# Transformer trunk: gated feed-forwards, differential attention and retention, with RMS norms

A Trainium2 kernel in Tile, and a series of changes to it. Each change is traced through the code, then its result is given.

The kernel runs two layers over 256 tokens: a gated feed-forward block, a mixer (differential attention, then retention) and a second feed-forward block, each preceded by an RMS norm and followed by a residual add. `Weights` streams weights from HBM on SP into tag `raw` (six slots); `round` copies a float32r `hi` on ACT and `remain` writes the residue `lo` on DVE, with four slots each for `hi` and `lo`, so that matmuls run as split products. `Flow` is a build-time clock that interleaves generator tasks and so fixes the order in which the code emits instructions. `lend` takes mixer outputs (`oT`, `mT`) from tag `raw`, and `give_back` returns the count once the output projection has moved past them. Data dependences and slots are tracked automatically, and `keep_order` adds an order in code sequence for the engines it is given.

## The inputs

The reference program's inputs, by name, type and shape:

~~~text
x: float32 [1, 256, 1024]
ffn1_norm: float32 [2, 1024]
ffn1_w_in: float32 [2, 1024, 5632]
ffn1_w_out: float32 [2, 2816, 1024]
mix_norm: float32 [2, 1024]
ffn2_norm: float32 [2, 1024]
ffn2_w_in: float32 [2, 1024, 5632]
ffn2_w_out: float32 [2, 2816, 1024]
da_w_in: float32 [1, 1024, 3072]
da_q_gain: float32 [1, 64]
da_k_gain: float32 [1, 64]
da_lambda: float32 [1, 4, 64]
da_subln: float32 [1, 128]
da_w_out: float32 [1, 1024, 1024]
rt_w_in: float32 [1, 1024, 6144]
rt_subln: float32 [1, 4, 512]
rt_w_out: float32 [1, 2048, 1024]
sg_w_in: float32 [0, 1024, 6144]
sg_v_gain: float32 [0, 3072]
sg_w_s: float32 [0, 8, 128, 128]
sg_b_s: float32 [0, 8, 128]
sg_w_out: float32 [0, 3072, 1024]
lr_w_in: float32 [0, 1024, 3072]
lr_conv_w: float32 [0, 4, 1536]
lr_conv_b: float32 [0, 1536]
lr_w_a: float32 [0, 12, 128, 128]
lr_b_a: float32 [0, 1536]
lr_w_x: float32 [0, 12, 128, 128]
lr_b_x: float32 [0, 1536]
lr_lambda: float32 [0, 1536]
lr_w_out: float32 [0, 1536, 1024]
~~~

## The kernel

This version passes the check below.

~~~python
import math
from contextlib import ExitStack
import numpy as np
import concourse.bass as bass
import concourse.tile as tile
from concourse import mybir
from concourse.masks import make_identity
from concourse._compat import with_exitstack
F32 = mybir.dt.float32
F32R = mybir.dt.float32r
BF16 = mybir.dt.bfloat16
AF = mybir.ActivationFunctionType
ALU = mybir.AluOpType
AX = mybir.AxisListType
P = 128
D = 1024
T = 256
NT = T // P
KD = D // P
FF = 2816
EPS = 1e-6
DA_H = 8
DH = 64
RT_H = 4
DV = 512
LAM_INIT = 0.8 - 0.6 * math.exp(0.0)
FAR = 1e30
ROOT_D = 32.0
TAIL = 2
C_DIST = 0
C_DEC = 384
C_END = C_DEC + RT_H * 384
def constants():
    c = np.zeros((P, C_END), np.float32)
    p = np.arange(P)[:, None]
    k = np.arange(T)[None, :]
    for off, n, q0 in ((0, P, 0), (P, T, P)):
        d = (q0 + p) - k[:, :n]
        c[:, C_DIST + off : C_DIST + off + n] = np.where(d >= 0, d, FAR)
    for h in range(RT_H):
        log_g = math.log(1.0 - 2.0 ** (-5.0 - h))
        d = k - p
        dec = np.where(d >= 0, np.exp(np.maximum(d, 0) * log_g), 0.0) / 16.0
        at = C_DEC + h * 384
        c[:, at : at + T] = dec
        c[:, at + T : at + 384] = dec[:, :P]
    return c
class Flow:
    SOON = 300
    def __init__(self):
        self.now, self.tasks, self.n = 0.0, [], 0
        self.urgent, self.idle = 0, lambda: None
        self.free = {"DVE": 0.0, "ACT": 0.0}
    def spawn(self, gen):
        task = {"gen": gen, "due": self.now, "done": False, "n": self.n}
        self.n += 1
        self.tasks.append(task)
        self.step(task)
        return task
    def step(self, task):
        try:
            task["due"] = self.now + next(task["gen"])
        except StopIteration:
            task["done"] = True
            self.tasks.remove(task)
    def tick(self, ns):
        self.now += ns
        while due := [t for t in self.tasks if t["due"] <= self.now]:
            self.step(min(due, key=lambda t: (t["due"], t["n"])))
        if not self.urgent:
            self.idle()
    def wait(self, until):
        while self.now < until:
            self.tick(min(200, until - self.now))
    def join(self, *tasks):
        for task in tasks:
            while not task["done"]:
                self.step(task)
    def charge(self, engine, ns):
        self.free[engine] = max(self.now, self.free[engine]) + ns
    def behind(self, engine, until):
        self.free[engine] = max(self.free[engine], until)
    def soon(self, at, by=0):
        return at <= self.now + self.SOON + by
class Timed:
    def __init__(self, flow, key, engine, fixed, each):
        self.flow, self.key, self.engine, self.fixed, self.each = flow, key, engine, fixed, each
    def __getattr__(self, name):
        issue = getattr(self.engine, name)
        def call(*args, **kw):
            n = max(math.prod(x.shape[1:]) for x in args if hasattr(x, "shape"))
            self.flow.charge(self.key, self.fixed + self.each * n)
            return issue(*args, **kw)
        return call
class Weights:
    RAW, PARTS = 6, 4
    def __init__(self, nc, vec, sca, pool, flow):
        self.nc, self.vec, self.sca, self.pool, self.flow = nc, vec, sca, pool, flow
        self.loads, self.specs = [], []
        self.raws, self.ready, self.parts, self.ends = [], [], [], []
        self.live = self.taken = self.freed = self.lent = 0
        self.landed = 0.0
        self.todo, self.rounded = [], []
        flow.idle = self.paced
    def add(self, src, shape, pieces=1, then=None):
        self.loads.append((src, shape, pieces, then))
        return len(self.loads) - 1
    def part(self, raw, pieces=1, first=None, then=None, frees=None):
        self.specs.append((raw, pieces, first, then, (raw,) if frees is None else frees))
    def cols(self, w, c0, n, k0=0, nk=KD, pieces=1):
        src = w[k0 * P : (k0 + nk) * P, c0 : c0 + n].rearrange("(k p) c -> p k c", p=P)
        self.part(self.add([src], [nk, n], pieces), pieces)
    def pair(self, w, c0, c1, n, k0, nk, pieces=1, then=None):
        src = [
            w[k0 * P : (k0 + nk) * P, c : c + n].rearrange("(k p) c -> p k c", p=P) for c in (c0, c1)
        ]
        return self.add(src, [nk, 2 * n], pieces, then)
    def rows(self, w, k0):
        src = w[k0 * P : (k0 + 2) * P, :].rearrange("(k p) c -> p k c", p=P)
        self.part(self.add([src], [2, w.shape[1]]))
    def seven(self, w, ci, cj, n):
        b22 = self.pair(w, *cj, n, 4, 4)
        b12 = self.pair(w, *cj, n, 0, 4, then=(b22 + 1, b22))
        b11 = self.pair(w, *ci, n, 0, 4)
        b21 = self.pair(w, *ci, n, 4, 4)
        self.part(b11, then=(b11, b12), frees=())
        yield
        self.part(b12, frees=())
        yield
        self.part(b21, frees=())
        yield
        self.part(b11, frees=())
        yield
        self.part(b12, first=(b12, b11, b21, ALU.add), frees=(b12, b21))
        yield
        self.part(b11, first=(b11, b11, b22, ALU.subtract))
        yield
        self.part(b22)
        yield
    def load(self, most=1000):
        while len(self.raws) < min(len(self.loads), most) and self.live < self.RAW - self.lent:
            i = len(self.raws)
            parts, shape, pieces, then = self.loads[i]
            raw = self.pool.tile([P] + shape, F32, tag="raw", name=f"raw{i}", bufs=self.RAW)
            n = shape[0] // pieces
            c = shape[-1] // len(parts)
            for k in range(0, shape[0], n):
                for j, part in enumerate(parts):
                    self.nc.sync.dma_start(
                        raw[:, k : k + n, j * c : (j + 1) * c], part[:, k : k + n, :]
                    )
            self.landed = max(self.landed, self.flow.now + 2000) + 1.5 * math.prod(shape)
            self.raws.append(raw)
            self.ready.append(self.landed)
            self.live += 1
            if then:
                self.dma_sum(*then)
    def dma_sum(self, to, by):
        self.nc.gpsimd.dma_start(self.raws[to], self.raws[by], accum_op=ALU.add)
        self.ready[to] = max(self.ready[to], self.ready[by], self.flow.now) + 9000
    def lend(self, name, dtype, shape):
        self.lent += 1
        return self.pool.tile([P] + shape, dtype, tag="raw", name=name, bufs=self.RAW)
    def give_back(self):
        self.lent -= 1
    def haste(self):
        return 2000 * max(0, 3 - (len(self.parts) - len(self.rounded) - self.taken))
    def can_round(self, forced=False):
        if self.todo:
            return True
        i = len(self.parts)
        if i >= min(len(self.specs), self.freed + self.PARTS):
            return False
        self.load()
        raw, _, first, _, _ = self.specs[i]
        need = [raw] if first is None else [raw, *first[1:3]]
        if max(need) >= len(self.raws):
            return False
        return forced or (
            all(self.flow.soon(self.ready[n]) for n in need)
            and (first is None or self.flow.soon(self.flow.free["DVE"], self.haste()))
        )
    def round(self):
        flow = self.flow
        if not self.todo:
            i = len(self.parts)
            raw, pieces, first, _, _ = self.specs[i]
            if first is not None:
                to, a, b, op = first
                flow.behind("DVE", max(self.ready[a], self.ready[b]))
                self.vec.tensor_tensor(self.raws[to], self.raws[a], self.raws[b], op)
                self.ready[to] = flow.free["DVE"]
            shape = self.loads[raw][1]
            hi = self.pool.tile([P] + shape, F32R, tag="hi", name=f"hi{i}", bufs=self.PARTS)
            lo = self.pool.tile([P] + shape, F32R, tag="lo", name=f"lo{i}", bufs=self.PARTS)
            n = shape[0] // pieces
            self.todo = [(i, slice(k, k + n)) for k in range(0, shape[0], n)]
            self.parts.append((hi, lo))
            self.ends.append(0)
        i, ks = self.todo.pop(0)
        raw = self.specs[i][0]
        flow.behind("ACT", self.ready[raw])
        self.sca.copy(self.parts[i][0][:, ks, :], self.raws[raw][:, ks, :])
        self.rounded.append((i, ks, not self.todo, flow.free["ACT"]))
    def remain(self):
        i, ks, last, end = self.rounded.pop(0)
        hi, lo = self.parts[i]
        raw, _, _, then, frees = self.specs[i]
        self.flow.behind("DVE", end)
        self.vec.tensor_tensor(
            lo[:, ks, :], self.raws[raw][:, ks, :], hi[:, ks, :], ALU.subtract
        )
        if last:
            self.ends[i] = self.flow.free["DVE"]
            if then:
                self.ready[then[0]] = max(self.ready[then[0]], self.ends[i])
                self.dma_sum(*then)
            for raw in frees:
                self.raws[raw] = None
                self.live -= 1
            self.load()
    def paced(self):
        flow = self.flow
        while True:
            by = self.haste()
            if self.rounded and flow.soon(self.rounded[0][3]) and flow.soon(flow.free["DVE"], by):
                self.remain()
            elif len(self.rounded) < 2 and flow.soon(flow.free["ACT"], by) and self.can_round():
                self.round()
            else:
                return
    def take(self):
        i = self.taken
        while len(self.ends) <= i or not self.ends[i]:
            if len(self.parts) > i and not (self.todo and self.todo[0][0] == i):
                self.remain()
            else:
                assert self.can_round(True)
                self.round()
        self.taken += 1
        self.flow.wait(self.ends[i] - 400)
        return self.parts[i]
    def free(self, n=1):
        self.freed += n
def issued(tc):
    return tc.nc.cur_bb.bb.instructions
def keep_order(tc, start, *engines):
    before = {}
    dep = mybir.DependencyInfo(mybir.DependencyClass.NoSync, mybir.DependencyReason.DATA)
    for ins in issued(tc)[start:]:
        if engines and ins.engine not in engines:
            continue
        if ins.engine in before:
            tc.add_manual_dep(ins, before[ins.engine], dep, reason="order")
        before[ins.engine] = ins.name
@with_exitstack
def trunk_kernel(ctx: ExitStack, tc: tile.TileContext, io, out: bass.AP):
    nc = tc.nc
    const = ctx.enter_context(tc.tile_pool(name="const", bufs=1))
    wpool = ctx.enter_context(tc.tile_pool(name="wpool", bufs=4))
    act = ctx.enter_context(tc.tile_pool(name="act", bufs=1))
    blkp = ctx.enter_context(tc.tile_pool(name="blkp", bufs=9))
    work = ctx.enter_context(tc.tile_pool(name="work", bufs=2))
    small = ctx.enter_context(tc.tile_pool(name="small", bufs=4))
    psum = ctx.enter_context(tc.tile_pool(name="psum", bufs=8, space=bass.MemoryType.PSUM))
    flow = Flow()
    vec = Timed(flow, "DVE", nc.vector, 160, 1.04)
    sca = Timed(flow, "ACT", nc.scalar, 190, 0.85)
    wts = Weights(nc, vec, sca, wpool, flow)
    def bank(name):
        return psum.tile([P, 512], F32, tag="ps", name=name)
    def blk(name, dtype, shape):
        return blkp.tile([P] + shape, dtype, tag="blk", name=name)
    h = [act.tile([P, D], F32, tag=f"h{t}", name=f"h{t}") for t in range(NT)]
    def load_x(t):
        for n in range(2):
            ns = slice(n * 512, (n + 1) * 512)
            nc.sync.dma_start(h[t][:, ns], io["x"][0, t * P : (t + 1) * P, ns])
    g_row = blk("g_row", F32, [D])[0:1, :]
    nc.sync.dma_start(g_row, io["ffn1_norm"][0:1, :])
    load_x(0)
    ident = const.tile([P, P], F32, name="ident")
    make_identity(nc, ident)
    half = const.tile([P, 8], F32, name="half")
    vec.memset(half, -0.5)
    ones = const.tile([1, P], F32, name="ones")
    vec.memset(ones, 1.0)
    PAIRS = {"a": (2, 3), "b": (5, 6), "c": (8, 9)}
    ITEMS = (
        "u0 u1 a a o0 a a o1 a u4 a o2 a b b o3 b b o4 b u7 b o5 b c c o6 c c o7 c c u10 c o8"
    ).split()
    def plan_ffn(w_in, w_out):
        first = not wts.specs
        cols = lambda j: (j * 256, FF + j * 256)
        pairs = {p: wts.seven(w_in, cols(i), cols(j), 256) for p, (i, j) in PAIRS.items()}
        for item in ITEMS:
            if item in pairs:
                next(pairs[item])
                continue
            j = int(item[1:])
            if item[0] == "u":
                for i in range(2):
                    pieces = (4, 2)[i] if first and j == 0 else 1
                    wts.part(wts.pair(w_in, *cols(j), 256, 4 * i, 4, pieces), pieces)
            else:
                wts.rows(w_out, 2 * j)
        for c in range(FF // 256 - TAIL, FF // 256):
            wts.rows(w_out, 2 * c)
    def plan_tokens(w, c0):
        for i in range(2):
            wts.cols(w, c0, 512, 4 * i, 4)
    plan_ffn(io["ffn1_w_in"][0], io["ffn1_w_out"][0])
    w = io["da_w_in"][0]
    for c0 in (0, D, 512, D + 512, 2 * D, 2 * D + 512):
        plan_tokens(w, c0)
    for c in range(KD // 2):
        wts.rows(io["da_w_out"][0], 2 * c)
    plan_ffn(io["ffn2_w_in"][0], io["ffn2_w_out"][0])
    plan_ffn(io["ffn1_w_in"][1], io["ffn1_w_out"][1])
    w = io["rt_w_in"][0]
    for hd in range(RT_H):
        plan_tokens(w, 2 * D + hd * DV)
        wts.cols(w, hd * 256, 256)
        wts.cols(w, D + hd * 256, 256)
        plan_tokens(w, 2 * D + RT_H * DV + hd * DV)
    for c in range(RT_H * DV // 256):
        wts.rows(io["rt_w_out"][0], 2 * c)
    plan_ffn(io["ffn2_w_in"][1], io["ffn2_w_out"][1])
    def mm(ps, lhsT, rhs, start, stop, more=False):
        nc.tensor.matmul(ps, lhsT=lhsT, rhs=rhs, start=start, stop=stop, skip_group_check=more)
        flow.tick(7 + rhs.free_size() / 2.4 if lhsT.dtype == F32R else 7 + rhs.free_size() / 0.6)
    xn = [None]
    def mm_tokens(ps, t, part, k0, nk, first, last):
        hi, lo = part
        for k in range(nk):
            xh = xn[0][:, k0 + k, t * P : (t + 1) * P]
            xl = xn[0][:, k0 + k, T + t * P : T + (t + 1) * P]
            mm(ps, xh, hi[:, k, :], first and k == 0, False)
            mm(ps, xl, hi[:, k, :], False, False)
            mm(ps, xh, lo[:, k, :], False, last and k == nk - 1)
    def mm_product(ps, left, part, more=False):
        hi, lo = part
        for k in range(KD // 2):
            lh, ll = left(k)
            mm(ps, lh, hi[:, k, :], k == 0 and not more, False, more)
            mm(ps, ll, hi[:, k, :], False, False, more)
            mm(ps, lh, lo[:, k, :], False, k == KD // 2 - 1, more)
        wts.free()
    def mm_cols(ps, part, c):
        hi, lo = part
        cs = slice(c * P, (c + 1) * P)
        for k in range(KD):
            both = [
                (ps, hi[:, k, cs], xn[0][:, k, :], k == 0, k == KD - 1),
                (ps[:, :T], lo[:, k, cs], xn[0][:, k, :T], False, False),
            ]
            for args in reversed(both) if k == KD - 1 else both:
                mm(*args)
    def transposes(name, src, n):
        pt = bank(name)
        for j in range(n):
            nc.tensor.transpose(pt[:, j * P : (j + 1) * P], src[:, j * P : (j + 1) * P], ident)
        flow.now += 115 * n
        return pt
    def proj_tokens(each, before=(None, None)):
        ws = [wts.take() for _ in range(2)]
        for t in range(NT):
            if before[t] is not None:
                flow.join(before[t])
            ps = bank(f"pj{flow.n}_{t}")
            for i, part in enumerate(ws):
                mm_tokens(ps, t, part, 4 * i, 4, i == 0, i == 1)
                if t == NT - 1:
                    wts.free()
            each(t, ps)
    def split_to(hi, lo, src):
        sca.copy(hi, src)
        flow.behind("DVE", flow.free["ACT"])
        vec.tensor_tensor(lo, src, hi, ALU.subtract)
    def sum_halves(out_ap, ps, name):
        rest = work.tile([P, T], F32, tag="hh", name=f"rest_{name}", bufs=4)
        sca.copy(rest, ps[:, T:])
        flow.behind("DVE", flow.free["ACT"])
        vec.tensor_tensor(out_ap, ps[:, :T], rest, ALU.add)
    def load_gain(src, scale=1.0, n=D, tag="gain"):
        g = work.tile([P, n], F32, tag=tag, name=f"g{flow.n}_{src.tensor.name}", bufs=1)
        nc.sync.dma_start(g, src.partition_broadcast(P))
        if scale != 1.0:
            vec.tensor_scalar_mul(g, g, scale)
        return g
    ssp = {}
    def square_half(t, n, name):
        if n == 0:
            ssp[t] = small.tile([P, 2], F32, tag=f"ssp{t}", name=f"ssp_{name}{t}", bufs=2)
        junk = work.tile([P, 512], BF16, tag="junk", name=f"junk_{name}{t}{n}", bufs=1)
        sca.activation(
            junk,
            h[t][:, n * 512 : (n + 1) * 512],
            AF.Square,
            scale=1.0 / ROOT_D,
            accum_out=ssp[t][:, n : n + 1],
        )
    def inv_rms(ss_ap, n, name):
        r = small.tile([P, n], F32, tag=f"r{n}", name=f"r_{name}")
        nc.gpsimd.tensor_tensor(r, ss_ap, half[:, :n], ALU.pow)
        return r
    def new_xn(name):
        return act.tile([P, KD, 2 * T], F32R, tag="xn", name=f"xn_{name}")
    xs = {}
    def norm_transpose(t, dst, gain, name, sums=None):
        v = small.tile([P, 1], F32, tag="ssv", name=f"v_{name}{t}")
        vec.tensor_scalar(v, ssp[t][:, 0:1], ssp[t][:, 1:2], EPS, ALU.add, ALU.add)
        r = inv_rms(v, 1, f"{name}{t}")
        x = xs[t] = blk(f"xs_{name}{t}", F32, [2, 512])
        for n in range(2):
            sl = slice(n * 512, (n + 1) * 512)
            vec.scalar_tensor_tensor(x[:, n, :], h[t][:, sl], r, gain[n], ALU.mult, ALU.mult)
        yield 3200
        for n in range(2):
            pt = transposes(f"pt_{name}{t}{n}", x[:, n, :], 4)
            split_to(
                dst[:, n * 4 : n * 4 + 4, t * P : (t + 1) * P],
                dst[:, n * 4 : n * 4 + 4, T + t * P : T + (t + 1) * P],
                pt.rearrange("p (k c) -> p k c", c=P),
            )
            if n == 0:
                yield 600
        if t == NT - 1:
            flow.urgent -= 1
            if sums is not None:
                sums.append(flow.spawn(sums_transpose(sums, name)))
    def sums_transpose(sums, name):
        x0, x1 = xs[0], xs[1]
        yield 500
        ab = blk(f"ab_{name}", F32, [2, 512])
        cd = blk(f"cd_{name}", F32, [2, 512])
        vec.tensor_tensor(ab[:, 0, :], x1[:, 1, :], x1[:, 0, :], ALU.subtract)
        vec.scalar_tensor_tensor(
            ab[:, 1, :], ab[:, 0, :], -1.0, x0[:, 0, :], ALU.mult, ALU.subtract
        )
        vec.tensor_tensor(cd[:, 0, :], x0[:, 0, :], x1[:, 0, :], ALU.subtract)
        vec.scalar_tensor_tensor(
            cd[:, 1, :], x0[:, 1, :], -1.0, ab[:, 1, :], ALU.mult, ALU.subtract
        )
        for i, src in ((2, cd), (1, ab), (0, ab), (3, cd)):
            yield max(1000, flow.free["DVE"] - flow.now + 500)
            pt = transposes(f"ps_{name}{i}", src[:, i % 2, :], 4)
            s = blk(f"sum_{name}{i}", F32R, [2, 4, P])
            split_to(s[:, 0], s[:, 1], pt.rearrange("p (k c) -> p k c", c=P))
            sums[i] = s
    class OutProj:
        def __init__(self, nk, src, coef, name, gain, last=False, sums=None):
            self.nk, self.src, self.coef, self.name = nk, src, coef, name
            self.gain, self.last, self.sums = gain, last, sums
            self.ys = None
        def mms(self, t, c0, n, c, part):
            hi, lo = part
            y = self.ys[t, c0 // 512][:, c0 % 512 : c0 % 512 + n]
            for k in range(2):
                kk = 2 * c + k
                ah, al = self.src(kk)
                ah, al = ah[:, t * P : (t + 1) * P], al[:, t * P : (t + 1) * P]
                cs = slice(c0, c0 + n)
                more = self.last and (t, c0 // 512) == (NT - 1, 1)
                mm(y, ah, hi[:, k, cs], kk == 0, False, more)
                mm(y, al, hi[:, k, cs], False, False, more)
                mm(y, ah, lo[:, k, cs], False, kk == self.nk - 1, more)
        def chunk(self, c):
            if self.ys is None:
                self.ys = {
                    (t, i): bank(f"y_{self.name}{t}{i}") for t in range(NT) for i in range(2)
                }
            part = wts.take()
            for t in range(NT):
                for i in range(2):
                    self.mms(t, i * 512, 512, c, part)
            wts.free()
        def finish(self):
            name, last = self.name, self.last
            pieces = [[(0, 512), (512, 512)] for _ in range(NT)]
            if last:
                pieces[-1][1:] = [(512, 256), (768, 256)]
            tails = [wts.take() for _ in range(TAIL)]
            tasks = []
            if not last:
                xn[0] = new_xn(name)
            for t in range(NT):
                for c0, n in pieces[t]:
                    if not last and (t, c0) == (0, 512):
                        flow.urgent += 1
                    for i, part in enumerate(tails):
                        self.mms(t, c0, n, self.nk // 2 - TAIL + i, part)
                        if t == NT - 1 and c0 + n == D:
                            wts.free()
                    cs = slice(c0, c0 + n)
                    y = self.ys[t, c0 // 512][:, c0 % 512 : c0 % 512 + n]
                    vec.scalar_tensor_tensor(
                        h[t][:, cs], y, self.coef, h[t][:, cs], ALU.mult, ALU.add
                    )
                    if last:
                        nc.sync.dma_start(out[0, t * P : (t + 1) * P, cs], h[t][:, cs])
                    else:
                        square_half(t, c0 // 512, name)
                if not last:
                    halves = [self.gain[:, :512], self.gain[:, 512:]]
                    tasks.append(
                        flow.spawn(norm_transpose(t, xn[0], halves, name, self.sums))
                    )
            return tasks
    def out_proj(nk, src, coef, name, gain, sums=None):
        y = OutProj(nk, src, coef, name, gain, sums=sums)
        for c in range(nk // 2 - TAIL):
            y.chunk(c)
        return y.finish()
    def new_sums():
        return [None] * 4
    def ffn(name, before, sums, next_gain, next_sums=None, last=False):
        hT, done, ends = {}, {}, {}
        def gate(tag, src, sign=1.0):
            s = work.tile([P, 256], F32, tag="s", name=f"s_{tag}")
            sca.activation(s, src[:, :256], AF.Silu, scale=sign)
            flow.behind("DVE", flow.free["ACT"])
            g = work.tile([P, 256], F32, tag="hh", name=f"g_{tag}", bufs=4)
            if sign == 1.0:
                vec.tensor_tensor(g, src[:, 256:], s, ALU.mult)
            else:
                vec.scalar_tensor_tensor(g, src[:, 256:], sign, s, ALU.mult, ALU.mult)
            return g, flow.free["DVE"]
        def finish_unit(j, gs):
            yield max(g[1] for g in gs) - flow.now + 500
            pt = bank(f"ptg_{name}{j}")
            for i in range(2):
                for t in range(NT):
                    at = (2 * i + t) * P
                    nc.tensor.transpose(
                        pt[:, at : at + P], gs[t][0][:, i * P : (i + 1) * P], ident
                    )
            flow.now += 300
            hT[j] = blk(f"hT_{name}{j}", F32R, [2, 2, T])
            split_to(hT[j][:, :, 0, :], hT[j][:, :, 1, :], pt.rearrange("p (i c) -> p i c", c=T))
            ends[j] = flow.free["DVE"]
        def unit(j):
            ws, gs = [], []
            for t in range(NT):
                if j == 0:
                    flow.join(before[t])
                if t == 0:
                    ws = [wts.take() for _ in range(2)]
                ps = bank(f"ps_{name}{j}{t}")
                for i, part in enumerate(ws):
                    mm_tokens(ps, t, part, 4 * i, 4, i == 0, i == 1)
                    if t == NT - 1:
                        wts.free()
                gs.append(gate(f"{name}{j}{t}", ps))
                if name == "f0" and j == t == 0:
                    keep_order(tc, opening)
            done[j] = flow.spawn(finish_unit(j, gs))
        def units(i, j):
            yield
            flow.join(sums[-1])
            tag = f"{name}{i}"
            def x(t, k0):
                ts, tl = slice(t * P, (t + 1) * P), slice(T + t * P, T + (t + 1) * P)
                return lambda k: (xn[0][:, k0 + k, ts], xn[0][:, k0 + k, tl])
            def s(n):
                return lambda k: (sums[n][:, 0, k, :], sums[n][:, 1, k, :])
            def out_of(what, ps):
                to = work.tile([P, 512], F32, tag="xs", name=f"{what}_{tag}", bufs=3)
                sca.copy(to, ps)
                return to, flow.free["ACT"]
            b1 = bank(f"b1_{tag}")
            mm_product(b1, x(0, 0), wts.take())
            p1, copied = out_of("p1", b1)
            yield
            b3 = bank(f"b3_{tag}")
            mm_product(b3, s(2), wts.take())
            p7, seven = out_of("p7", b3)
            yield
            b2 = bank(f"b2_{tag}")
            mm_product(b2, x(0, 4), wts.take())
            flow.behind("DVE", copied)
            vec.tensor_tensor(p1, b2, p1, ALU.add)
            g11 = gate(f"{tag}_11", p1)
            yield
            flow.wait(copied)
            mm_product(b1, s(1), wts.take(), True)
            u2, copied = out_of("u2", b1)
            yield
            flow.wait(seven)
            mm_product(b3, x(1, 4), wts.take(), True)
            flow.behind("DVE", copied)
            vec.tensor_tensor(u2, b3, u2, ALU.add)
            g21 = gate(f"{tag}_21", u2)
            done[i] = flow.spawn(finish_unit(i, (g11, g21)))
            yield
            flow.wait(copied)
            mm_product(b1, s(0), wts.take(), True)
            vec.scalar_tensor_tensor(p7, b1, -1.0, p7, ALU.mult, ALU.subtract)
            summed = flow.free["DVE"]
            g22 = gate(f"{tag}_22", p7)
            yield
            flow.wait(summed)
            mm_product(b1, s(3), wts.take(), True)
            g12 = gate(f"{tag}_12", b1, -1.0)
            done[j] = flow.spawn(finish_unit(j, (g12, g22)))
            yield
        def src(k):
            flow.join(done[k // 2])
            flow.wait(ends[k // 2])
            return hT[k // 2][:, k % 2, 0, :], hT[k // 2][:, k % 2, 1, :]
        y = OutProj(FF // P, src, 0.5, f"{name}o", next_gain, last, next_sums)
        pairs = {p: units(*ij) for p, ij in PAIRS.items()}
        for p in pairs.values():
            next(p)
        for item in ITEMS:
            if item in pairs:
                next(pairs[item])
            else:
                {"u": unit, "o": y.chunk}[item[0]](int(item[1:]))
        return y.finish()
    def attention(before, next_gain, next_sums):
        dist = const.tile([P, 384], F32, name="dist")
        nc.sync.dma_start(dist, io["consts"][:, C_DIST : C_DIST + 384])
        gq = const.tile([P, 1], F32, name="gq")
        gk = const.tile([P, 1], F32, name="gk")
        go = const.tile([P, 1], F32, name="go")
        for m in range(2):
            ms = slice(m * DH, (m + 1) * DH)
            nc.sync.dma_start(gq[ms, :], io["da_q_gain"].rearrange("a d -> d a"))
            nc.sync.dma_start(gk[ms, :], io["da_k_gain"].rearrange("a d -> d a"))
        nc.sync.dma_start(go, io["da_subln"].rearrange("a d -> d a"))
        vec.tensor_scalar_mul(gk, gk, math.sqrt(DH))
        vec.tensor_scalar_mul(go, go, math.sqrt(2 * DH) * (1.0 - LAM_INIT))
        lam = work.tile([P, 4, DH], F32, tag="a", name="lam")
        nc.sync.dma_start(lam, io["da_lambda"][0].partition_broadcast(P))
        lp = const.tile([P, 2, DH], F32, name="lp")
        vec.tensor_tensor(lp, lam[:, 0::2, :], lam[:, 1::2, :], ALU.mult)
        ls = const.tile([P, 2], F32, name="ls")
        vec.tensor_reduce(ls, lp, AX.X, ALU.add)
        le = const.tile([P, 2], F32, name="le")
        sca.activation(le, ls, AF.Exp)
        nlam = const.tile([P, 1], F32, name="nlam")
        vec.tensor_scalar(nlam, le[:, 1:2], le[:, 0:1], LAM_INIT, ALU.subtract, ALU.subtract)
        def grouped_norm(ps, ng, dim, name, w0, w1):
            sq = work.tile([P, 512], F32, tag="xs", name=f"sq_{name}", bufs=3)
            sca.activation(sq, ps, AF.Square)
            ss = small.tile([P, ng], F32, tag=f"ss{ng}", name=f"ss_{name}")
            vec.tensor_reduce(ss, sq.rearrange("p (g d) -> p g d", d=dim), AX.X, ALU.add)
            vec.tensor_scalar_add(ss, ss, dim * EPS)
            r = inv_rms(ss, ng, name)
            yield w0
            qn = work.tile([P, 512], F32, tag="xs", name=f"qn_{name}", bufs=3)
            vec.tensor_tensor(
                qn.rearrange("p (g d) -> p g d", d=dim),
                ps.rearrange("p (g d) -> p g d", d=dim),
                r.unsqueeze(2).broadcast_to([P, ng, dim]),
                ALU.mult,
            )
            yield w1
            return transposes(f"ptn_{name}", qn, 4).rearrange("p (j c) -> p j c", c=P)
        def heads_norm(t, ps, dst, gcol, name):
            pt = yield from grouped_norm(ps, 8, DH, name, 4000, 7000)
            sca.activation(dst[:, :, t * P : (t + 1) * P], pt, AF.Identity, scale=gcol)
        def proj_heads(gcol, name, before=(None, None)):
            dst = blk(f"T_{name}", F32, [4, T])
            tasks = []
            proj_tokens(
                lambda t, ps: tasks.append(
                    flow.spawn(heads_norm(t, ps, dst, gcol, f"{name}{t}"))
                ),
                before,
            )
            return dst, tasks
        sides = (slice(0, P), slice(P, 384))
        def head(g, hh, qT, kT, need, wait, res):
            yield wait
            flow.join(*need)
            slope = 2.0 ** (-8.0 * (g * 4 + hh + 1) / DA_H)
            z = small.tile([P, 4], F32, tag="z", name=f"z_{g}{hh}")
            ps_ = []
            for m in range(2):
                name = f"{g}{hh}{m}"
                ms = slice(m * DH, (m + 1) * DH)
                ps = bank(f"s_{name}")
                nc.tensor.matmul(
                    ps[:, 0:P], lhsT=qT[ms, hh, 0:P], rhs=kT[ms, hh, 0:P], start=True, stop=True
                )
                nc.tensor.matmul(
                    ps[:, P:384], lhsT=qT[ms, hh, P:T], rhs=kT[ms, hh, :], start=True, stop=True
                )
                flow.now += 650
                sb = work.tile([P, 384], F32, tag="a", name=f"sb_{name}")
                vec.scalar_tensor_tensor(sb, dist, -slope, ps[:, :384], ALU.mult, ALU.add)
                nm = small.tile([P, 2], F32, tag="nm", name=f"nm_{name}")
                p = work.tile([P, 384], F32, tag="sb"[m], name=f"p_{name}")
                for t, cs in enumerate(sides):
                    vec.tensor_reduce(nm[:, t : t + 1], sb[:, cs], AX.X, ALU.max, negate=True)
                    sca.activation(
                        p[:, cs],
                        sb[:, cs],
                        AF.Exp,
                        bias=nm[:, t : t + 1],
                        accum_out=z[:, 2 * m + t : 2 * m + t + 1],
                    )
                ps_.append(p)
            yield (2500, 5000)[g]
            rz = small.tile([P, 4], F32, tag="rz", name=f"rz_{g}{hh}")
            vec.reciprocal(rz, z)
            vec.tensor_scalar(rz[:, 2:4], rz[:, 2:4], nlam, None, ALU.mult)
            a = work.tile([P, 384], F32, tag="att", name=f"att_{g}{hh}")
            for t, cs in enumerate(sides):
                vec.tensor_scalar(
                    ps_[1][:, cs], ps_[1][:, cs], rz[:, 2 + t : 3 + t], None, ALU.mult
                )
                vec.scalar_tensor_tensor(
                    a[:, cs], ps_[0][:, cs], rz[:, t : t + 1], ps_[1][:, cs], ALU.mult, ALU.add
                )
            yield (6500, 5500)[g]
            pt = transposes(f"pa_{g}{hh}", a, 3)
            if hh % 2 == 0:
                res[g, hh // 2] = blk(f"aT_{g}{hh}", F32, [2, 384])
            sca.copy(res[g, hh // 2][:, hh % 2, :], pt[:, :384])
        aTs, oT = {}, {}
        def values(g, v, need, outs):
            po = [bank(f"po_{g}{t}") for t in range(NT)]
            for hh in range(4):
                flow.join(need[hh])
                if hh == 0:
                    yield (800, 5000)[g]
                aT = aTs[g, hh // 2][:, hh % 2, :]
                hs = slice(hh * P, (hh + 1) * P)
                for t, cs, vt, first, last in (
                    (0, slice(0, P), 0, True, True),
                    (1, slice(P, T), 0, True, False),
                    (1, slice(T, 384), 1, False, True),
                ):
                    nc.tensor.matmul(
                        po[t][:, hs], lhsT=aT[:, cs], rhs=v[:, vt, hs], start=first, stop=last
                    )
                flow.now += 670
                yield 0
            norms = [flow.spawn(values_norm(g, t, po[t], outs)) for t in range(NT)]
            yield 0
            flow.join(*norms)
        def values_norm(g, t, po, outs):
            wait = (2500, (3500, 4500)[t])[g]
            pt = yield from grouped_norm(po, 4, 2 * DH, f"o{g}{t}", 3500, wait)
            hi = outs[:, :, 0, t * P : (t + 1) * P]
            lo = outs[:, :, 1, t * P : (t + 1) * P]
            sca.activation(hi, pt, AF.Identity, scale=go)
            flow.behind("DVE", flow.free["ACT"])
            vec.scalar_tensor_tensor(lo, pt, go, hi, ALU.mult, ALU.subtract)
        heads = {}
        for g in range(2):
            qT, tq = proj_heads(gq, f"q{g}", before if g == 0 else (None, None))
            kT, tk = proj_heads(gk, f"k{g}")
            waits = [(11000, 12000)[g] + 4000 * hh for hh in range(4)]
            heads[g] = [
                flow.spawn(head(g, hh, qT, kT, tq + tk, wait, aTs)) for hh, wait in enumerate(waits)
            ]
        tv = []
        for g in range(2):
            v = blk(f"v_{g}", F32, [NT, 512])
            proj_tokens(lambda t, ps, v=v: sca.copy(v[:, t, :], ps))
            oT[g] = wts.lend(f"oT_{g}", F32R, [4, 2, T])
            tv.append(flow.spawn(values(g, v, heads[g], oT[g])))
        def src(k):
            flow.join(tv[k // 4])
            if k == 4 and wts.lent == 2:
                wts.give_back()
            return oT[k // 4][:, k % 4, 0, :], oT[k // 4][:, k % 4, 1, :]
        ready = out_proj(KD, src, 1.0, "dao", next_gain, next_sums)
        wts.give_back()
        return ready
    def retention(before, next_gain, next_sums):
        mT, done = [], []
        def mix(hd, v, qk, sg, sub, dec, pair):
            yield 4000
            sT = bank(f"sT_{hd}")
            for cs, ks, qs in (
                (slice(0, T), slice(0, P), slice(0, T)),
                (slice(T, 384), slice(P, T), slice(P, T)),
            ):
                for dk in range(2):
                    nc.tensor.matmul(
                        sT[:, cs],
                        lhsT=qk[:, 2 + dk, ks],
                        rhs=qk[:, dk, qs],
                        start=dk == 0,
                        stop=dk == 1,
                    )
            flow.now += 1300
            pT = work.tile([P, 384], F32, tag="att", name=f"pT_{hd}")
            vec.tensor_tensor(pT, sT[:, :384], dec, ALU.mult)
            ph = work.tile([P, 384], F32R, tag="s", name=f"ph_{hd}")
            pl = work.tile([P, 384], F32R, tag="b", name=f"pl_{hd}")
            split_to(ph, pl, pT)
            yield 3500
            po = [bank(f"rpo_{hd}{t}") for t in range(NT)]
            for t, cs, vt, first, last in (
                (0, slice(0, P), 0, True, True),
                (1, slice(P, T), 0, True, False),
                (1, slice(T, 384), 1, False, True),
            ):
                for lhs, rhs in ((ph, 0), (ph, 1), (pl, 0)):
                    nc.tensor.matmul(
                        po[t],
                        lhsT=lhs[:, cs],
                        rhs=v[rhs][:, vt, :],
                        start=first and lhs is ph and rhs == 0,
                        stop=last and lhs is pl,
                    )
            flow.now += 2000
            rs = []
            for t in range(NT):
                junk = work.tile([P, 512], BF16, tag="junk", name=f"rj_{hd}{t}", bufs=1)
                ss = small.tile([P, 1], F32, tag="ssr", name=f"ssr_{hd}{t}")
                sca.activation(junk, po[t], AF.Square, accum_out=ss)
                vec.tensor_scalar_add(ss, ss, DV * EPS)
                rs.append(inv_rms(ss, 1, f"rt{hd}{t}"))
            yield from gated(hd, po, rs, sg, pair)
        def gated(hd, po, rs, sg, pair):
            while len(gates[hd]) < NT:
                yield 1000
            ms = []
            for t in range(NT):
                m = work.tile([P, 512], F32, tag="xs", name=f"m_{hd}{t}", bufs=3)
                vec.scalar_tensor_tensor(m, po[t], rs[t], sg[:, t, :], ALU.mult, ALU.mult)
                ms.append(m)
            yield 4500
            for t in range(NT):
                pt = transposes(f"ptm_{hd}{t}", ms[t], 4).rearrange("p (j c) -> p j c", c=P)
                split_to(
                    pair[:, :, 0, t * P : (t + 1) * P], pair[:, :, 1, t * P : (t + 1) * P], pt
                )
                yield 0
        gates = {}
        for hd in range(RT_H):
            dec = work.tile([P, 384], F32, tag="dec", name=f"dec_{hd}", bufs=1)
            nc.sync.dma_start(dec, io["consts"][:, C_DEC + hd * 384 : C_DEC + (hd + 1) * 384])
            sub = load_gain(io["rt_subln"][0, hd], math.sqrt(DV), DV, "sub")
            v = [blk(f"rv_{hd}{i}", F32R, [NT, DV]) for i in range(2)]
            proj_tokens(
                lambda t, ps: split_to(v[0][:, t, :], v[1][:, t, :], ps),
                before if hd == 0 else (None, None),
            )
            qk = blk(f"rqk_{hd}", F32, [4, T])
            for i in range(2):
                part = wts.take()
                for c in range(2):
                    ps = bank(f"pqk_{hd}{i}{c}")
                    mm_cols(ps, part, c)
                    if c == 1:
                        wts.free()
                    sum_halves(qk[:, 2 * i + c, :], ps, f"qk{hd}{i}{c}")
            sg = blk(f"sg_{hd}", F32, [NT, DV])
            pair = wts.lend(f"mT_{hd}", F32R, [4, 2, T])
            mT.append(pair)
            gates[hd] = []
            done.append(flow.spawn(mix(hd, v, qk, sg, sub, dec, pair)))
            def gate(t, ps):
                sca.activation(sg[:, t, :], ps, AF.Silu)
                vec.tensor_tensor(sg[:, t, :], sg[:, t, :], sub, ALU.mult)
                gates[hd].append(t)
            proj_tokens(gate)
        def src(k):
            flow.join(done[k // 4])
            if RT_H - wts.lent < k // 4:
                wts.give_back()
            return mT[k // 4][:, k % 4, 0, :], mT[k // 4][:, k % 4, 1, :]
        ready = out_proj(RT_H * DV // P, src, 1.0, "rto", next_gain, next_sums)
        wts.give_back()
        return ready
    wts.load(1)
    load_x(1)
    wts.load()
    warm = bank("warm")
    for _ in range(3):
        nc.tensor.transpose(warm[:, :P], ident, ident)
    g0 = [bank(f"g0{n}") for n in range(2)]
    for n in range(2):
        nc.tensor.matmul(
            g0[n], lhsT=ones, rhs=g_row[:, n * 512 : (n + 1) * 512], start=True, stop=True
        )
    for _ in range(3):
        nc.tensor.transpose(warm[:, :P], ident, ident)
    xn[0] = new_xn("in")
    flow.urgent += 1
    ready = []
    opening = len(issued(tc))
    for n in range(2):
        square_half(0, n, "in")
    sums = new_sums()
    ready.append(flow.spawn(norm_transpose(0, xn[0], g0, "in")))
    for _ in range(4):
        wts.round()
    for _ in range(2):
        wts.remain()
    flow.join(ready[0])
    for _ in range(2):
        wts.remain()
    for n in range(2):
        square_half(1, n, "in")
    for _ in range(4):
        wts.round()
    wts.remain()
    ready.append(flow.spawn(norm_transpose(1, xn[0], g0, "in", sums)))
    for _ in range(3):
        wts.remain()
    ready = ffn("f0", ready, sums, load_gain(io["mix_norm"][0]))
    sums = new_sums()
    ready = attention(ready, load_gain(io["ffn2_norm"][0]), sums)
    then = new_sums()
    ready = ffn("f1", ready, sums, load_gain(io["ffn1_norm"][1]), then)
    ready = ffn("f2", ready, then, load_gain(io["mix_norm"][1]))
    sums = new_sums()
    ready = retention(ready, load_gain(io["ffn2_norm"][1]), sums)
    ffn("f3", ready, sums, None, last=True)
    keep_order(tc, 0, mybir.EngineType.SP, mybir.EngineType.PE)
    assert wts.freed == len(wts.specs) and not flow.tasks
_INS = [
    "x", "ffn1_norm", "ffn1_w_in", "ffn1_w_out", "mix_norm", "ffn2_norm", "ffn2_w_in", "ffn2_w_out",
    "da_w_in", "da_q_gain", "da_k_gain", "da_lambda", "da_subln", "da_w_out",
    "rt_w_in", "rt_subln", "rt_w_out",
]
def kernel(**inputs):
    import concourse.bacc as _bacc
    from concourse.bass_utils import run_bass_kernel_spmd as _run
    nc = _bacc.Bacc("TRN2", target_bir_lowering=False, num_devices=1)
    arrays, io = {}, {}
    given = {n: np.ascontiguousarray(inputs[n]) for n in _INS} | {"consts": constants()}
    for name, a in given.items():
        arrays[f"in_{name}_dram"] = a
        io[name] = nc.dram_tensor(
            f"in_{name}_dram", a.shape, mybir.dt.from_np(a.dtype), kind="ExternalInput"
        ).ap()
    out = nc.dram_tensor("out_0_dram", (1, T, D), F32, kind="ExternalOutput").ap()
    with tile.TileContext(nc) as tc:
        trunk_kernel(tc, io, out)
    r = _run(nc, [arrays], core_ids=[0])
    return r.results[0]["out_0_dram"]
~~~

## The check

Each version is built for the chip and then run in the instruction-level simulator with its race detector on. The run must end, and the outputs must be finite and agree with the reference within bounds. A version can fail by a data race (a PSUM bank conflict among them), a semaphore race, a deadlock, NaN or inf, wrong values, a read of memory that it has not written, or a refusal by the build. The simulator fills memory that was never written with NaN and refuses most reads of bytes that still belong to an earlier tile. Tile gives a tile its slot at its first write; tiles of one tag take their slots in the order in which the code first writes them, while other ready work may be reordered; a deadlock over slots is found when the kernel is built.

## Change 1, to the kernel above

~~~diff
--- before.py
+++ after.py
@@ -158,8 +158,9 @@
     def dma_sum(self, to, by):
         self.nc.gpsimd.dma_start(self.raws[to], self.raws[by], accum_op=ALU.add)
         self.ready[to] = max(self.ready[to], self.ready[by], self.flow.now) + 9000
+    def reserve(self, n=1):
+        self.lent += n
     def lend(self, name, dtype, shape):
-        self.lent += 1
         return self.pool.tile([P] + shape, dtype, tag="raw", name=name, bufs=self.RAW)
     def give_back(self):
         self.lent -= 1
@@ -916,7 +917,7 @@
     sums = new_sums()
     ready = retention(ready, load_gain(io["ffn2_norm"][1]), sums)
     ffn("f3", ready, sums, None, last=True)
-    keep_order(tc, 0, mybir.EngineType.SP, mybir.EngineType.PE)
+    keep_order(tc, 0, mybir.EngineType.SP)
     assert wts.freed == len(wts.specs) and not flow.tasks
 _INS = [
     "x", "ffn1_norm", "ffn1_w_in", "ffn1_w_out", "mix_norm", "ffn2_norm", "ffn2_w_in", "ffn2_w_out",
~~~

The change moves the `lent` increment from `lend` into a new `reserve` that nothing calls, and narrows the final `keep_order` from SP and PE to SP alone. Two things are to be checked: whether every raw and lent tile of tag `raw` still gets a slot when `load` does not count `oT` and `mT`, and whether matmuls sharing a PSUM bank stay correctly ordered without the PE chain.

`load` runs while `self.live < self.RAW - self.lent`. With `lent` at 0, six raws are live when ACT first writes `oT_0`. The oldest leaves after its `round` copy on ACT and its `remain` on DVE. Only SP is chained, so both can be scheduled ahead of that write; their `hi` and `lo` slots come from a `v` part whose matmuls read no `oT`. For `oT_1`, the first two `da_w_out` parts read only `oT_0`; for `mT_3`, the first six `rt_w_out` parts read only `mT_0` to `mT_2`. Their matmuls free slots for further rounds. The closing `give_back()` calls take `lent` to -1 and -2, and surplus raw DMAs wait on SP for later `remain`s.

A `bank` tile is `[P, 512]` F32, 2048 bytes, one whole bank, so only matmuls on one tile share it. In `po[1]` each head's group is two matmuls, and a `start` clears written bits across the bank, as the Trainium skill's PSUM page states. Dependences are tracked per bank, so same-bank accesses within a tile keep code order without the PE chain.

Verdict: it passes the check.

Result: the version passed the check.

## Change 2, on top of change 1

~~~diff
--- before.py
+++ after.py
@@ -752,6 +752,7 @@
             flow.behind("DVE", flow.free["ACT"])
             vec.scalar_tensor_tensor(lo, pt, go, hi, ALU.mult, ALU.subtract)
         heads = {}
+        wts.reserve(2)
         for g in range(2):
             qT, tq = proj_heads(gq, f"q{g}", before if g == 0 else (None, None))
             kT, tk = proj_heads(gk, f"k{g}")
@@ -836,7 +837,10 @@
                 )
                 yield 0
         gates = {}
+        wts.reserve(1)
         for hd in range(RT_H):
+            if hd > 0:
+                wts.reserve(1)
             dec = work.tile([P, 384], F32, tag="dec", name=f"dec_{hd}", bufs=1)
             nc.sync.dma_start(dec, io["consts"][:, C_DEC + hd * 384 : C_DEC + (hd + 1) * 384])
             sub = load_gain(io["rt_subln"][0, hd], math.sqrt(DV), DV, "sub")
@@ -917,7 +921,7 @@
     sums = new_sums()
     ready = retention(ready, load_gain(io["ffn2_norm"][1]), sums)
     ffn("f3", ready, sums, None, last=True)
-    keep_order(tc, 0, mybir.EngineType.SP)
+    keep_order(tc, 0, mybir.EngineType.SP, mybir.EngineType.Activation)
     assert wts.freed == len(wts.specs) and not flow.tasks
 _INS = [
     "x", "ffn1_norm", "ffn1_w_in", "ffn1_w_out", "mix_norm", "ffn2_norm", "ffn2_w_in", "ffn2_w_out",
~~~

The change calls `reserve` at the start of `attention` and for each head of `retention`, and adds Activation to the engines held in code order. Two things are to be checked: whether `live` plus `lent` is at most `RAW` when ACT first writes each `oT` and `mT`, and whether `lent` matches what the `give_back` tests in both `src` functions expect.

`reserve(2)` runs before the first q projection. `self.freed + self.PARTS` then allows `remain` for at most four attention parts. `oT_0` is written after the first `v` projection's parts are taken, ten parts in, so at least six `remain`s lie between. Each frees one raw and `load` refills only while `live < 4`: four raws and two lent tiles make six. In `retention`, head `hd` sets `lent` to `hd + 1` while `live` is at most `6 - hd`. Six parts are taken before `gated` passes its loop, four at most were remained earlier, so two `remain`s bring `live` to `5 - hd` or less. All of them precede the ACT write in code, so ACT's order blocks none.

In `attention`, `k == 4 and wts.lent == 2` meets `lent` at 2 and leaves 1; the closing `give_back` leaves 0. In `retention`, `lent` is 4, and `RT_H - wts.lent < k // 4` reads 0 < 1 at `k` 4, 1 < 2 at 8 and 2 < 3 at 12. That leaves 1, and the closing call leaves 0.

Verdict: it passes the check.

Result: the version passed the check.

## Change 3, to the kernel above

~~~diff
--- before.py
+++ after.py
@@ -916,7 +916,7 @@
     sums = new_sums()
     ready = retention(ready, load_gain(io["ffn2_norm"][1]), sums)
     ffn("f3", ready, sums, None, last=True)
-    keep_order(tc, 0, mybir.EngineType.SP, mybir.EngineType.PE)
+    keep_order(tc, 0)
     assert wts.freed == len(wts.specs) and not flow.tasks
 _INS = [
     "x", "ffn1_norm", "ffn1_w_in", "ffn1_w_out", "mix_norm", "ffn2_norm", "ffn2_w_in", "ffn2_w_out",
~~~

The change calls the final `keep_order` without an engine list, so every engine's instructions are held in code order. Two things are to be checked: whether tiles of tags `blk`, `xs` and `ps` get slots without waiting on work later in any engine's order, and whether the first writes of `oT` and `mT` get `raw` slots without waiting on a later `round` or `remain`.

Up to `values_norm` for `g = 0`, tag `blk` holds at most four `T_` tiles, four `aT_` tiles and `v_0`, nine of nine. Two `qn` and one `sq` share `xs`. Score, `pa_` and `ptn_` banks are read out in the step that fills them. These slots come from earlier code.

`lend` follows the first `v` projection, with `live` kept at 6 by `load`. The second `da_w_out` part passes `self.freed + self.PARTS` only at that projection's last `wts.free()`, with no tick before `lend`; the first one's 1931 ns copy and `remain` fit in the preceding twelve matmuls of 220 ns. `values` yields 800, then joins its norms inside one `tick`, too soon for a 1931 ns copy to reach `remain`.

ACT's Identity write into `oT_0` thus needs one of six slots, all held by raws. Each raw is released only by a `remain` on DVE, ordered behind `vec.scalar_tensor_tensor(lo, pt, go, hi, ALU.mult, ALU.subtract)`. That instruction reads `oT_0`, so the circle closes.

Verdict: it deadlocks.

Result: the version deadlocked.

~~~text
DeadlockException: Deadlock detected!
Tile oT_0_2160 (needed by I-2243, InstActivation from kernel.py::93) is waiting for a slot of tag 'raw' of pool 'wpool' (bufs=6); all of that tag's slots are held by raw46_1764, raw47_1821, raw48_1910, raw49_2081, raw50_2117, raw51_2147.
If the tiles on a line above must be live at the same time, raise bufs= for their tag or give some of them another tag.
  line 938, in kernel: with tile.TileContext(nc) as tc:
~~~

## Change 4, to the kernel above

~~~diff
--- before.py
+++ after.py
@@ -916,7 +916,7 @@
     sums = new_sums()
     ready = retention(ready, load_gain(io["ffn2_norm"][1]), sums)
     ffn("f3", ready, sums, None, last=True)
-    keep_order(tc, 0, mybir.EngineType.SP, mybir.EngineType.PE)
+    keep_order(tc, 0, mybir.EngineType.SP, mybir.EngineType.DVE)
     assert wts.freed == len(wts.specs) and not flow.tasks
 _INS = [
     "x", "ffn1_norm", "ffn1_w_in", "ffn1_w_out", "mix_norm", "ffn2_norm", "ffn2_w_in", "ffn2_w_out",
~~~

The change replaces PE with DVE in the final `keep_order`, so SP and DVE follow code order and PE does not. Two things are to be checked: whether each `oT` and `mT` can get a `raw` slot without a `remain` that follows its `lo` write on DVE, and whether accumulation groups sharing a PSUM bank keep their order without the PE chain.

`lend` for `oT_0` follows the first `v` projection, with `live` at 6. The second `da_w_out` part passes `self.freed + self.PARTS` only at that projection's last `wts.free()`; the first one's copy and `remain` fit in the twelve matmuls before. `values` yields 800 and joins its norms inside one `tick`, while a part's copy is charged 1931 ns before its `remain`. DVE's order is therefore `vec.scalar_tensor_tensor(lo, pt, go, hi, ALU.mult, ALU.subtract)`, then the six raws' `remain`s.

ACT is free to make the second part's copy early, but its subtract stays behind `lo`. `lo` reads `oT_0`, and `oT_0` waits for one of the six slots those subtracts release. The next copy lacks a `hi` slot too: two belong to `da_w_out` parts that need `oT_0`, two to the second `v` projection, whose `t = 1` bank follows a norm bank fed by a `qn` on DVE behind `lo`.

The PSUM groups are not at fault: a `bank` tile fills one bank, and same-bank accesses within a tile keep code order. Nothing can proceed.

Verdict: it deadlocks.

Result: the version deadlocked.

~~~text
DeadlockException: Deadlock detected!
Tile hi56_2386 (needed by I-2388, InstTensorCopy from kernel.py::93) is waiting for a slot of tag 'hi' of pool 'wpool' (bufs=4); all of that tag's slots are held by hi52_2043, hi53_2073, hi54_2135, hi55_2262.
Tile oT_0_2160 (needed by I-2243, InstActivation from kernel.py::93) is waiting for a slot of tag 'raw' of pool 'wpool' (bufs=6); all of that tag's slots are held by raw46_1764, raw47_1821, raw48_1910, raw49_2081, raw50_2117, raw51_2147.
If the tiles on a line above must be live at the same time, raise bufs= for their tag or give some of them another tag.
  line 938, in kernel: with tile.TileContext(nc) as tc:
~~~

## Change 5, on top of change 2

~~~diff
--- before.py
+++ after.py
@@ -921,7 +921,7 @@
     sums = new_sums()
     ready = retention(ready, load_gain(io["ffn2_norm"][1]), sums)
     ffn("f3", ready, sums, None, last=True)
-    keep_order(tc, 0, mybir.EngineType.SP, mybir.EngineType.Activation)
+    keep_order(tc, 0, mybir.EngineType.SP, mybir.EngineType.DVE)
     assert wts.freed == len(wts.specs) and not flow.tasks
 _INS = [
     "x", "ffn1_norm", "ffn1_w_in", "ffn1_w_out", "mix_norm", "ffn2_norm", "ffn2_w_in", "ffn2_w_out",
~~~

The change replaces Activation with DVE in the final `keep_order`, leaving the `reserve` calls in `attention` and `retention` as they are. Two things are to be checked: whether those calls bring `live` plus `lent` within `RAW` before `oT` and `mT` are first written, and whether no DVE instruction waits on a `blk`, `work` or `ps` slot that a later DVE instruction must release.

`attention` reserves two slots when at most four of its parts can have been remained. `oT_0` is written after ten parts are taken, so at least six `remain`s lie between, and `load` refills only while `live < 4`: four plus two is six. Head `hd` of `retention` starts with `live` at most `6 - hd` and sets `lent` to `hd + 1`. Of the six parts it takes before `mT` is written, two at least are remained after the reservation, so `live` is at most `5 - hd`. The releases needed all precede the `lo` write in DVE's order.

Counted in code order, `ps` peaks in `units` at four `y` banks, `b1`, `b3`, `b2` and one `ptg` bank, eight of eight. `blk` holds at most four `T_`, four `aT_` and one `v_` tile, nine of nine; two heads of `rv` pairs, `qk` and `sg` make eight. `xs` holds two `qn` and one `sq`. In `att`, heads start 4000 apart and `a` is transposed 6500 or 5500 later, so two overlap; `p` in `s` and `b` is last read 2500 or 5000 later, so at most two overlap. Every older holder's last reader stands earlier in code, so no DVE instruction waits on a later one.

Verdict: it passes the check.

Result: the version passed the check.

## Change 6, on top of change 1

~~~diff
--- before.py
+++ after.py
@@ -752,6 +752,7 @@
             flow.behind("DVE", flow.free["ACT"])
             vec.scalar_tensor_tensor(lo, pt, go, hi, ALU.mult, ALU.subtract)
         heads = {}
+        wts.reserve(2)
         for g in range(2):
             qT, tq = proj_heads(gq, f"q{g}", before if g == 0 else (None, None))
             kT, tk = proj_heads(gk, f"k{g}")
@@ -917,7 +918,7 @@
     sums = new_sums()
     ready = retention(ready, load_gain(io["ffn2_norm"][1]), sums)
     ffn("f3", ready, sums, None, last=True)
-    keep_order(tc, 0, mybir.EngineType.SP)
+    keep_order(tc, 0, mybir.EngineType.SP, mybir.EngineType.Activation)
     assert wts.freed == len(wts.specs) and not flow.tasks
 _INS = [
     "x", "ffn1_norm", "ffn1_w_in", "ffn1_w_out", "mix_norm", "ffn2_norm", "ffn2_w_in", "ffn2_w_out",
~~~

The change reserves two `raw` slots at the start of `attention`, adds no reservation in `retention`, and adds Activation to the final `keep_order`. Two things are to be checked: whether `live` falls to four before ACT first writes `oT_0` and `oT_1`, and whether each `mT` can get a `raw` slot without a `round` copy that comes later in ACT's order.

`reserve(2)` runs with at most four attention parts remained, and `oT_0` is written after ten are taken. At least six `remain`s lie between and `load` refills only while `live < 4`, so `oT_0` and `oT_1` find two slots. Two `give_back` calls then return `lent` to 0.

In `retention` nothing raises `lent`, so every `remain` is followed by a load that restores `live` to 6. `gated` polls every 1000, then yields 4500, so `mT_0` is first written at most about 5.5 µs into head 1. Head 1's k part may be rounded from the start of that span; its 1931 ns copy and `remain` fit, and its raw is replaced. The first gate part must wait for `wts.free()` on head 1's first `v` part, after 36 matmuls of 220 ns, 7.9 µs.

ACT's order is thus the `mT_0` copy, then the `round` copies of all six live raws. `mT_0` waits for one of six slots; a slot opens after a `remain`; that `remain` reads the `hi` written by a copy behind `mT_0`. The circle closes.

Verdict: it deadlocks.

Result: the version deadlocked.

~~~text
DeadlockException: Deadlock detected!
Tile mT_0_5506 (needed by I-5652, InstTensorCopy from kernel.py::93) is waiting for a slot of tag 'raw' of pool 'wpool' (bufs=6); all of that tag's slots are held by raw125_5411, raw126_5445, raw127_5477, raw128_5522, raw129_5600, raw130_5634.
If the tiles on a line above must be live at the same time, raise bufs= for their tag or give some of them another tag.
  line 940, in kernel: with tile.TileContext(nc) as tc:
~~~
